# A change to a kernel

A Trainium2 kernel in Tile. Each change is traced through the code before it is run; then its result is given, and at the end why.

## The inputs

From the reference program:

~~~python
D_MODEL = 2048
BATCH = 1
SEQ = 256
DEPTH = 2
DEC_BATCH = 8
DEC_SEQ = 4
PAST_LEN = 2048
PAGE_SIZE = 128
N_MIXERS = 2
N_CONV_LAYERS = (DEPTH + 1) // 2
N_SSM_LAYERS = DEPTH // 2
N_META = 16
D_CONV = D_MODEL
CONV_WIDTH = 3
SSM_GROUP_WIDTH = 16
SSM_GROUPS = D_MODEL // SSM_GROUP_WIDTH
SSM_STATE = 64
D_FF = 4 * D_MODEL
NORM_EPS = 1e-6
kernel_name = "hybrid_shortconv_s5_decoder_step"
~~~

The reference program's inputs, by name, type and shape:

~~~text
x_prompt: float32 [1, 256, 2048]
x_sample: float32 [8, 4, 2048]
state_conv: float32 [1, 8, 2, 2048]
state_ssm_re: float32 [1, 8, 128, 64]
state_ssm_im: float32 [1, 8, 128, 64]
meta_tokens: float32 [16, 2048]
norm_mixer: float32 [2, 2048]
norm_mlp: float32 [2, 2048]
norm_final: float32 [2048]
conv_w_in: float32 [1, 2048, 6144]
conv_w: float32 [1, 3, 2048]
conv_w_out: float32 [1, 2048, 2048]
ssm_lambda_re: float32 [1, 128, 64]
ssm_lambda_im: float32 [1, 128, 64]
ssm_log_step: float32 [1, 128]
ssm_b_re: float32 [1, 128, 64, 16]
ssm_b_im: float32 [1, 128, 64, 16]
ssm_c_re: float32 [1, 128, 16, 64]
ssm_c_im: float32 [1, 128, 16, 64]
ssm_d: float32 [1, 2048]
ssm_glu_w_a: float32 [1, 2048, 2048]
ssm_glu_w_b: float32 [1, 2048, 2048]
mlp_w_up: float32 [2, 2048, 8192]
mlp_w_down: float32 [2, 8192, 2048]
~~~

## The kernel

This version passes the check below. Parts that the changes do not touch are left out, as marked.

~~~python
import math
from contextlib import ExitStack
import concourse.bass as bass
import concourse.tile as tile
from concourse import mybir
from concourse.masks import make_identity
F32 = mybir.dt.float32
F32R = mybir.dt.float32r
I32 = mybir.dt.int32
AF = mybir.ActivationFunctionType
ALU = mybir.AluOpType
PSUM = bass.MemoryType.PSUM
DRAM = bass.MemoryType.DRAM
P = 128
D = 2048
DFF = 8192
NT = D // P
NK = 76
NP = 68
NS = 8
NM = 4
NL = NK - NM
N0 = 4 * NK
N1 = 4 * NL
EPS = 1e-6
LOOK = 2
NRAW = 4
BGOFF = 14
ULAG = 2
WP = 15
EARLY = [(("b", 0), 2), (("a", 0), 2), (("b", 1), 2), (("a", 1), 4), (("b", 2), 6), (("a", 2), 8), (("b", 3), 12)]
LATE = EARLY + [(("a", 3), 0)]
PERSTEP = ((0, 0), (0, 0), (0, 1), (1, 1), (1, 1), (1, 1), (0, 1), (1, 1), (1, 1), (1, 1), (1, 1), (1, 0), (0, 1),
           (1, 1), (1, 1), (1, 0))
class WeightStream:
    def __init__(self, nc, pool, slots):
        self.nc, self.pool, self.slots = nc, pool, slots
        self.raw, self.split = {}, {}
        self.idx = 0
        self.ndma = 0
        self.nprep = 0
        self.limit = len(slots)
    def dma_to(self, n):
        while self.ndma < min(n, self.limit):
            r = self.pool.tile([P, 2, 512], F32, tag="raw", name="raw", bufs=NRAW)
            self.nc.sync.dma_start(out=r, in_=self.slots[self.ndma][0])
            self.raw[self.ndma] = r
            self.ndma += 1
    def prep_to(self, n):
        while self.nprep < min(n, self.limit):
            i = self.nprep
            self.dma_to(i + 1)
            r = self.raw.pop(i)
            hi = self.pool.tile([P, 2, 512], F32R, tag="whi", name="whi", bufs=3)
            lo = self.pool.tile([P, 2, 512], F32R, tag="wlo", name="wlo", bufs=3)
            self.nc.scalar.activation(out=hi, in_=r, func=AF.Copy)
            eng = self.nc.gpsimd if self.slots[i][1] == "pool" else self.nc.vector
            eng.tensor_tensor(out=lo, in0=r, in1=hi.bitcast(F32), op=ALU.subtract)
            self.split[i] = (hi, lo)
            self.nprep += 1
    def take(self):
        i = self.idx
        self.prep_to(i + LOOK + 1)
        self.dma_to(i + LOOK + 1 + NRAW)
        self.idx += 1
        return self.split.pop(i)
def build(ctx, tc, I, O, dbg=None):
    nc = tc.nc
    V, S, G, T = nc.vector, nc.scalar, nc.gpsimd, nc.tensor
    cp = ctx.enter_context(tc.tile_pool(name="cp", bufs=1))
    wp = ctx.enter_context(tc.tile_pool(name="wp", bufs=1))
    rp = ctx.enter_context(tc.tile_pool(name="rp", bufs=1))
    tp = ctx.enter_context(tc.tile_pool(name="tp", bufs=2))
    pp = ctx.enter_context(tc.tile_pool(name="pp", bufs=1, space=PSUM))
    dp = ctx.enter_context(tc.tile_pool(name="dp", bufs=1, space=DRAM))
    ctx.enter_context(tc.manual_schedule())
    banks = pp.tile([P, 4096], F32, name="banks")
    turn = [0]
    def psum():
        turn[0] += 1
        i = (turn[0] - 1) % 7
        return banks[:, i * 512:(i + 1) * 512]
    def psum1():
        return banks[:, 3584:4096]
    slots = []
    def wslot(w, k0, c0, eng="dve"):
        slots.append((w[k0 * P:(k0 + 2) * P, c0:c0 + 512].rearrange("(t p) c -> p t c", p=P), eng))
    def wgroup(w, kts, c0, eng="dve"):
        for k0 in range(kts[0], kts[-1] + 1, 2):
            wslot(w, k0, c0, eng)
    KALL = list(range(NT))
    def wmlp(l):
        up, down = I["mlp_w_up"][l], I["mlp_w_down"][l]
        for f in range(9):
            if f < 8:
                for mg in range(2):
                    wgroup(up, KALL, f * 1024 + mg * 512)
            if f > 0:
                for mg in range(4):
                    wgroup(down, list(range((f - 1) * 8, f * 8)), mg * 512)
    w_in = I["conv_w_in"][0]
    for mg in range(4):
        for off in (D, 2 * D, 0):
            wgroup(w_in, KALL, off + mg * 512)
    for mg in range(4):
        wgroup(I["conv_w_out"][0], KALL, mg * 512)
    wmlp(0)
    gname = {"a": "ssm_glu_w_a", "b": "ssm_glu_w_b"}
    for (n, mg), c in EARLY:
        wgroup(I[gname[n]][0], KALL[:c], mg * 512)
    for (n, mg), c in LATE:
        wgroup(I[gname[n]][0], KALL[c:], mg * 512)
    wmlp(1)
    W = WeightStream(nc, wp, slots)
    tasks = []
    bg = []
    heavy = [True]
    def later(fn, delay=1, front=False):
        if front:
            i = 0
            while i < len(tasks) and tasks[i][2]:
                i += 1
            tasks.insert(i, (W.idx + delay, fn, True))
        else:
            tasks.append((W.idx + delay, fn, False))
    pend = []
    def run_pend():
        p = pend[:]
        pend.clear()
        for f in reversed(p):
            f()
    def pop_tasks(n):
        run_pend()
        if tasks and tasks[0][2] and tasks[0][0] <= W.idx:
            tasks.pop(0)[1]()
            if heavy[0]:
                return
        k = 0
        i = 0
        while i < len(tasks) and k < n:
            if not tasks[i][2] and tasks[i][0] <= W.idx:
                tasks.pop(i)[1]()
                k += 1
            else:
                i += 1
    def flush():
        while tasks or pend:
            run_pend()
            if tasks:
                tasks.pop(0)[1]()
    def slot_order(si, last):
        if last:
            return [(m, kk) for m in range(4) for kk in range(2)]
        order = [(m, kk) for kk in range(2) for m in range(4 if si else 3)]
        if si == 0:
            order += [(3, 0), (3, 1)]
        return order
    def products(ps, kts, rhs, n):
        def mm(m, kk, si, hi, lo):
            xh, xl = rhs(kts[si + kk])
            o = ps[m][:, :n]
            wh, wl = hi[:, kk, m * P:(m + 1) * P], lo[:, kk, m * P:(m + 1) * P]
            T.matmul(out=o, lhsT=wh, rhs=xh, start=si == 0 and kk == 0, stop=False)
            T.matmul(out=o, lhsT=wh, rhs=xl, start=False, stop=False)
            T.matmul(out=o, lhsT=wl, rhs=xh, start=False, stop=si + 2 >= len(kts) and kk == 1)
        return mm
    def group(kts, rhs, n, rate=1, fast=False):
        ps = [psum() for _ in range(4)]
        mm = products(ps, kts, rhs, n)
        for si in range(0, len(kts), 2):
            while si == 0 and len(tasks) > 3 and tasks[3][2]:
                tasks.pop(0)[1]()
            run_pend()
            hi, lo = W.take()
            order = slot_order(si, si + 2 >= len(kts))
            for m, kk in order[:4]:
                mm(m, kk, si, hi, lo)
            pop_tasks(rate)
            for m, kk in order[4:]:
                mm(m, kk, si, hi, lo)
            if len(tasks) > 5 or fast:
                pop_tasks(rate)
            else:
                run_pend()
            if bg:
                f = bg[0]
                if hasattr(f, "__next__"):
                    if next(f, bg) is bg:
                        bg.pop(0)
                else:
                    bg.pop(0)
                    if f is not None:
                        it = f()
                        if hasattr(it, "__next__") and next(it, bg) is not bg:
                            bg.insert(0, it)
        return ps
    ident = cp.tile([P, P], F32, name="ident")
    ones = cp.tile([P, P], F32, name="ones")
    pv = cp.tile([P, P], F32, name="pv")
    a4 = cp.tile([P, 5, 64], F32, name="a4")
    h = cp.tile([P, NT, N0], F32, name="h")
    acc = cp.tile([P, N0], F32, name="acc")
    rstd = cp.tile([P, N0], F32, name="rstd")
    rstd2 = cp.tile([P, N0], F32, name="rstd2")
    one1 = cp.tile([P, 1], F32, name="one1")
    MIX, MLP, FIN, CONV = 0, 32, 64, 80
    def pcol(base, t):
        return pv[:, base + t:base + t + 1]
    V.memset(one1, 1.0)
    V.memset(ones, 1.0)
    make_identity(nc, ident)
    G.memset(acc, 0.0)
    def warm_pe(n):
        ps = psum1()
        for _ in range(n):
            T.matmul(out=ps[:, :P], lhsT=ones, rhs=ones, start=True, stop=True)
    warm_pe(4)
    wc = tp.tile([P, 1], F32, tag="warm", name="wc")
    S.activation(out=wc, in_=one1, func=AF.Sqrt)
    xin = rp.tile([P, 2 * 8 * N0], F32, tag="HID", name="xin", bufs=2)
    xin2 = rp.tile([P, 2 * 8 * N0], F32, tag="HID", name="xin2", bufs=2)
    xc = [xin[:, 0:4096].rearrange("p (j c) -> p j c", j=4), xin2[:, 0:4096].rearrange("p (j c) -> p j c", j=4)]
    big = rp.tile([P, 12000], F32, tag="BIG", name="big")
    vyr = rp.tile([P, 2304], F32, tag="VYR", name="vyr")
    past = big[:, 6400:6656].rearrange("p (t r) -> p t r", t=NT)
    ncv = big[:, 6656:6944].rearrange("p (t r) -> p t r", t=NT)
    meta = I["meta_tokens"].rearrange("(k j) d -> k j d", j=4)
    xpr = I["x_prompt"][0].rearrange("(k j) d -> k j d", j=4)
# ... lines 229 to 231 left out
    def load_xp(c, n):
        nc.sync.dma_start(out=xc[c // 1024][NM:NP, :, c % 1024:c % 1024 + n], in_=xpr[:, :, c:c + n])
# ... lines 234 to 256 left out
    def cols(ap, n):
        v = ap.rearrange("p (j k) -> p j k", j=4)
        return v[:, :, v.shape[2] - n // 4:]
    def square_acc(t, n, eng=None, first=None, tag="sq", late=False):
# ... lines 261 to 264 left out
        if eng is None:
            sq = tp.tile([P, N0], F32, tag=tag, name="sq")
# ... lines 267 to 269 left out
        def add():
            (eng if eng is not None and t < 10 else V).tensor_tensor(out=acc[:, :n], in0=acc[:, :n], in1=sq[:, :n], op=ALU.add)
        if late:
            pend.append(lambda: pend.append(add))
        elif eng is None:
            pend.append(add)
        else:
            add()
    def scale_hi(x, t, n, base):
        S.activation(out=cols(x[:, 0, t, :n], n), in_=cols(h[:, t, :], n), func=AF.Copy, scale=pcol(base, t))
    def scale_lo(x, t, n, base):
        V.scalar_tensor_tensor(out=cols(x[:, 1, t, :n], n), in0=cols(h[:, t, :], n), scalar=pcol(base, t),
                               in1=cols(x[:, 0, t, :n], n).bitcast(F32), op0=ALU.mult, op1=ALU.subtract)
    def norm_tile(x, t, n, base, eng=None):
        square_acc(t, n, eng)
        scale_hi(x, t, n, base)
        pend.append(lambda: scale_lo(x, t, n, base))
    def rsqrt_from(ps, s, y, out, then=None):
        V.tensor_scalar(out=s, in0=ps, scalar1=1.0 / D, scalar2=EPS, op0=ALU.mult, op1=ALU.add)
        S.activation(out=out, in_=s, func=AF.Sqrt)
        def rest():
            V.reciprocal(out=y, in_=out)
            V.tensor_tensor(out=out, in0=y, in1=y, op=ALU.mult)
            V.scalar_tensor_tensor(out=out, in0=out, scalar=-0.5, in1=s, op0=ALU.mult, op1=ALU.mult)
            V.scalar_tensor_tensor(out=out, in0=out, scalar=1.5, in1=y, op0=ALU.add, op1=ALU.mult)
            if then is not None:
                then()
        pend.append(rest)
    def make_rstd(n, then=None):
        ps = psum1()
        T.matmul(out=ps[:, :n], lhsT=ones, rhs=acc[:, :n], start=True, stop=True)
        s = tp.tile([P, N0], F32, tag="sq", name="ns")
        y = tp.tile([P, N0], F32, tag="sq", name="ny")
        rsqrt_from(ps[:, :n], s[:, :n], y[:, :n], rstd[:, :n], then)
    xs = rp.tile([P, 2, NT, N0], F32R, tag="XS", name="xs")
    def params():
        ps = psum1()
        T.transpose(out=ps[:, :32], in_=prow[:32], identity=ident[:32, :32])
        V.tensor_copy(out=pv[:, :32], in_=ps[:, :32])
    def params2():
        ps = psum1()
        T.transpose(out=ps[:, :96], in_=prow2[:96], identity=ident[:96, :96])
        pend.append(lambda: V.tensor_copy(out=pv[:, 32:], in_=ps[:, :96]))
    def load_x(t, ps):
        for j in range(4):
            T.transpose(out=ps[:, j * NK:(j + 1) * NK],
                        in_=xc[t // 8][:NK, j, (t % 8) * P:(t % 8 + 1) * P], identity=ident[:NK, :NK])
        return ps
    def load_cp(t, ps):
        V.tensor_copy(out=h[:, t, :], in_=ps[:, :N0])
        scale_hi(xs, t, N0, MIX)
    def load_tile(t):
        ps = load_x(t, psum1())
        def cp():
            load_cp(t, ps)
            pend.append(lambda: scale_lo(xs, t, N0, MIX))
        pend.append(cp)
    p8 = [load_x(0, psum())]
    params()
    load_cp(0, p8[0])
    for t in range(1, 4):
        p8.append(load_x(t, psum()))
        load_cp(t, p8[t])
        if t == 1:
# ... lines 334 to 337 left out
    for t in range(4, 8):
        p8.append(load_x(t, psum()))
    W.prep_to(3)
    load_cp(4, p8[4])
    def lo_of(*ts):
        pend.append(lambda: [scale_lo(xs, t, N0, MIX) for t in ts])
    def squares(t, n):
        for u in range(t, t + n):
            square_acc(u, N0, G, False)
# ... lines 347 to 352 left out
    def load_past():
        ps = psum1()
        for t in range(NT):
            T.transpose(out=ps[:, t * 16:(t + 1) * 16], in_=scv[:, t * P:(t + 1) * P], identity=ident[:16, :16])
        pend.append(lambda: V.tensor_copy(out=past, in_=ps[:, :256].rearrange("p (t r) -> p t r", t=NT)))
    def rstd_conv():
        make_rstd(N0, lambda: V.tensor_tensor(out=rstd2, in0=rstd, in1=rstd, op=ALU.mult))
    d_b = dp.tile([2, 64, P, 16], F32, name="d_b")
    d_c = dp.tile([2, 64, P, 80], F32, name="d_c")
    d_m1 = dp.tile([NT, 2, 64, 4, 2, 64], F32, name="d_m1")
    d_m2 = dp.tile([NT, 2, 64, 4, 2, 64], F32, name="d_m2")
    d_u = dp.tile([D, N0], F32, name="d_u")
    d_rot = dp.tile([NT, P, 12 * NP], F32, name="d_rot")
    d_t = dp.tile([4, 16, P, 16, 4], F32, name="d_t")
    def prep_tasks():
        L = []
# ... lines 369 to 371 left out
        MAGIC = 12582912.0
        TWO_PI_A, TWO_PI_B = 6.28125, 1.9340515136718750e-3
        TWO_PI_C = 2 * math.pi - TWO_PI_A - TWO_PI_B
        EXPC = [1.0 / math.factorial(k) for k in range(9)]
        def nat(i, n=64):
            return st["vy"][:, i * 64:i * 64 + n]
        def t_alloc():
            st["vy"] = rp.tile([P, 2304], F32, tag="VYR", name="nat")
            st["big"] = rp.tile([P, 12000], F32, tag="BIG", name="prep")
            bg_ = st["big"]
            G.dma_start(out=nat(0), in_=I["ssm_lambda_re"][0])
            G.dma_start(out=nat(1), in_=I["ssm_lambda_im"][0])
            G.dma_start(out=nat(2, 1), in_=I["ssm_log_step"].rearrange("o g -> g o"))
            G.dma_start(out=nat(30, 16), in_=I["ssm_d"][0].rearrange("(g c) -> g c", c=16))
            G.dma_start(out=nat(31, 16), in_=I["norm_mixer"][1].rearrange("(g c) -> g c", c=16))
            G.dma_start(out=bg_[:, 0:1024], in_=I["ssm_b_re"][0].rearrange("g p c -> g (p c)"))
            G.dma_start(out=bg_[:, 1024:2048], in_=I["ssm_b_im"][0].rearrange("g p c -> g (p c)"))
        L.append(t_alloc)
        L += [None] * 3
        def vexp(x, out, ta, tb, tcc):
# ... lines 392 to 405 left out
        def t_exp():
            yield from vexp(nat(2, 1), nat(3, 1), nat(4, 1), nat(5, 1), nat(6, 1))
            yield
            V.tensor_scalar(out=nat(7), in0=nat(0), scalar1=nat(3, 1), scalar2=None, op0=ALU.mult)
            yield from vexp(nat(7), nat(24), nat(4), nat(5), nat(6))
# ... lines 411 to 425 left out
        def cmul(o, a, b):
            t = nat(4)
            V.tensor_tensor(out=nat(o), in0=nat(a), in1=nat(b), op=ALU.mult)
            V.tensor_tensor(out=t, in0=nat(a + 1), in1=nat(b + 1), op=ALU.mult)
            V.tensor_tensor(out=nat(o), in0=nat(o), in1=t, op=ALU.subtract)
            V.tensor_tensor(out=nat(o + 1), in0=nat(a), in1=nat(b + 1), op=ALU.mult)
            V.tensor_tensor(out=t, in0=nat(a + 1), in1=nat(b), op=ALU.mult)
            V.tensor_tensor(out=nat(o + 1), in0=nat(o + 1), in1=t, op=ALU.add)
# ... lines 434 to 453 left out
        def t_wnorm():
            for o, n in ((st["big"][:, 0:1024], 64), (st["big"][:, 1024:2048], 64), (nat(30, 16), 1)):
                v = o.rearrange("g (p c) -> g p c", c=16)
                V.tensor_tensor(out=v, in0=v, in1=nat(31, 16).unsqueeze(1).to_broadcast([P, n, 16]), op=ALU.mult)
                if n > 1:
                    yield
        def t_pow():
            for o, a, b in ((10, 8, 8), (12, 10, 8), (14, 10, 10), (18, 16, 8), (20, 18, 8), (22, 20, 8)):
                cmul(o, a, b)
                if o != 22:
                    yield
        def t_a4():
            ps = psum1()
            for ri in range(2):
                T.transpose(out=ps[:64, ri * P:(ri + 1) * P], in_=nat(14 + ri), identity=ident)
            V.memset(nat(28, P), 0.0)
            for x in range(4):
                T.matmul(out=ps[32 * x:32 * x + 16, 256:256 + P], lhsT=nat(30, 16), rhs=ident, start=True, stop=True)
            yield
            for x in range(4):
                sl = slice(32 * x, 32 * x + 16)
                V.tensor_copy(out=nat(28, 32)[sl].rearrange("r (c s) -> r c s", s=4),
                              in_=ps[sl, 256:256 + P].rearrange("r (c x s) -> r c x s", x=4, s=4)[:, :, x, :])
                V.tensor_copy(out=nat(29, 16)[sl], in_=ident[sl, sl])
            yield
            for g2 in range(2):
                sl = slice(g2 * 64, g2 * 64 + 64)
                re = ps[:64, 0:P].rearrange("p (q g) -> p q g", g=2)[:, :, g2]
                im = ps[:64, P:2 * P].rearrange("p (q g) -> p q g", g=2)[:, :, g2]
                V.tensor_copy(out=a4[sl, 0, :], in_=re)
                V.tensor_copy(out=a4[sl, 1, :], in_=im)
        def t_unit():
            def unit(o, c, s_):
                V.tensor_tensor(out=nat(5), in0=nat(c), in1=nat(c), op=ALU.mult)
                V.tensor_tensor(out=nat(6), in0=nat(s_), in1=nat(s_), op=ALU.mult)
                V.tensor_tensor(out=nat(5), in0=nat(5), in1=nat(6), op=ALU.add)
                V.tensor_scalar(out=nat(5), in0=nat(5), scalar1=-0.5, scalar2=1.5, op0=ALU.mult, op1=ALU.add)
                V.tensor_tensor(out=nat(o), in0=nat(c), in1=nat(5), op=ALU.mult)
                V.tensor_tensor(out=nat(o + 1), in0=nat(s_), in1=nat(5), op=ALU.mult)
            unit(0, 26, 25)
            yield
            cmul(2, 0, 0)
            yield
            cmul(0, 2, 2)
            yield
            unit(0, 0, 1)
            V.tensor_tensor(out=nat(27), in0=nat(24), in1=nat(24), op=ALU.mult)
            V.tensor_tensor(out=nat(27), in0=nat(27), in1=nat(27), op=ALU.mult)
        def t_a4b():
            ps = psum1()
            for x, n in enumerate((27, 0, 1)):
                T.transpose(out=ps[:64, x * P:(x + 1) * P], in_=nat(n), identity=ident)
            yield
            for g2 in range(2):
                sl = slice(g2 * 64, g2 * 64 + 64)
                V.tensor_copy(out=a4[sl, 2:5, :],
                              in_=ps[:64, 0:3 * P].rearrange("p (x q g) -> p x q g", x=3, g=2)[:, :, :, g2])
        L += [t_exp, t_trig, t_abar]
        L.extend([t_wnorm, t_pow, None, t_a4, t_unit, t_a4b])
        def t_w(ri, tau):
            bg_ = st["big"]
            b = [bg_[:, x * 1024:(x + 1) * 1024].rearrange("g (p c) -> g p c", c=16) for x in range(2)]
            tmp = bg_[:, 2048:3072].rearrange("g (p c) -> g p c", c=16)
            wb = bg_[:, 3072:7168].rearrange("g (p t c) -> g p t c", t=4, c=16)
            e = [nat(16 + 2 * tau + x).unsqueeze(2).to_broadcast([P, 64, 16]) for x in range(2)]
            o = wb[:, :, tau, :]
            V.tensor_tensor(out=o, in0=b[ri], in1=e[0], op=ALU.mult)
            yield
            V.tensor_tensor(out=tmp, in0=b[1 - ri], in1=e[1], op=ALU.mult)
            yield
            V.tensor_tensor(out=o, in0=o, in1=tmp, op=ALU.subtract if ri == 0 else ALU.add)
        def t_wm(ri, tau):
            bg_ = st["big"]
            wb = bg_[:, 3072:7168].rearrange("g (p t c) -> g p t c", t=4, c=16)
            mb = bg_[:, 7168:11264].rearrange("g (j c p) -> g j c p", j=4, c=16)
            S.activation(out=mb[:, 3 - tau], in_=wb[:, :, tau, :].rearrange("g p c -> g c p"), func=AF.Copy)
        def t_wout(ri):
            bg_ = st["big"]
            G.dma_start(out=d_b[ri].rearrange("p g c -> g p c"),
                        in_=bg_[:, 3072:7168].rearrange("g (p t c) -> g p t c", t=4, c=16)[:, :, 0, :])
        def t_m1out(ri, a):
            for g in (2 * a, 2 * a + 1):
                G.dma_start(out=d_m1[:, g % 2, :, g // 2, ri, :],
                            in_=st["big"][g::8, 7168:11264].rearrange("t (x p) -> t x p", p=64))
        for ri in range(2):
            for tau in range(4):
                L.append(lambda ri=ri, tau=tau: t_w(ri, tau))
            L += [None]
            for tau in range(4):
                L.append(lambda ri=ri, tau=tau: t_wm(ri, tau))
            L += [None, lambda ri=ri: t_wout(ri)]
            L += [lambda ri=ri, a=a: t_m1out(ri, a) for a in range(4)]
            L += [None] * 6
        def t_cload():
            bg_ = st["big"] = rp.tile([P, 12000], F32, tag="BIG", name="prep2")
            G.dma_start(out=bg_[:, 0:1024], in_=I["ssm_c_re"][0].rearrange("g c p -> g (c p)"))
            G.dma_start(out=bg_[:, 1024:2048], in_=I["ssm_c_im"][0].rearrange("g c p -> g (c p)"))
        def t_cneg():
            bg_ = st["big"]
            S.activation(out=bg_[:, 1024:2048], in_=bg_[:, 1024:2048], func=AF.Copy, scale=-1.0)
        L.extend([t_cload, None, None, None, t_cneg])
        def cbuf(ri, hf):
            off = 4096 + ((ri * 2 + hf) % 2) * 2560
            return st["big"][:, off:off + 2560].rearrange("g (p x) -> g p x", p=32)
        def t_m2(ri, hf, i):
            bg_ = st["big"]
            ps_ = slice(hf * 32, hf * 32 + 32)
            c = [bg_[:, x * 1024:(x + 1) * 1024].rearrange("g (c p) -> g p c", c=16)[:, ps_, :] for x in range(2)]
            if i == 0:
                o = cbuf(ri, hf)[:, :, 0:16]
                S.activation(out=o, in_=c[ri], func=AF.Copy)
                return
            o = cbuf(ri, hf)[:, :, 16:80].rearrange("g p (c i) -> g p c i", i=4)[:, :, :, i - 1]
            tmp = bg_[:, 2048:2560].rearrange("g (p c) -> g p c", c=16)
            a = [nat(8 + 2 * (i - 1) + x)[:, ps_].unsqueeze(2).to_broadcast([P, 32, 16]) for x in range(2)]
            V.tensor_tensor(out=o, in0=c[ri], in1=a[0], op=ALU.mult)
            yield
            V.tensor_tensor(out=tmp, in0=c[1 - ri], in1=a[1], op=ALU.mult)
            yield
            V.tensor_tensor(out=o, in0=o, in1=tmp, op=ALU.add if ri == 0 else ALU.subtract)
        def t_m2out(ri, hf, a):
            cb = cbuf(ri, hf)
            ps_ = slice(hf * 32, hf * 32 + 32)
            if a == 0:
                G.dma_start(out=d_c[ri].rearrange("p g x -> g p x")[:, ps_, :], in_=cb)
            for g in (2 * a, 2 * a + 1):
                G.dma_start(out=d_m2[:, g % 2, ps_, g // 2, ri, :],
                            in_=cb[g::8, :, 16:80])
        for ri in range(2):
            for hf in range(2):
                for i in range(5):
                    L.append(lambda ri=ri, hf=hf, i=i: t_m2(ri, hf, i))
                    L += [None] * (i == 0)
                for a in range(4):
                    L.append(lambda ri=ri, hf=hf, a=a: t_m2out(ri, hf, a))
        L += [None] * 4
        def t_kalloc():
            st["big"] = rp.tile([P, 12000], F32, tag="BIG", name="prep3")
        def kld(c):
            off = (c % 2) * 1536
            b = st["big"]
            return (b[:, off:off + 256].rearrange("r (g c) -> r g c", g=16),
                    b[:, off + 256:off + 1536].rearrange("r (g x) -> r g x", g=16))
        def t_kload(c):
            wl, cl = kld(c)
            gs = slice(c * 16, c * 16 + 16)
            G.dma_start(out=wl, in_=d_b.rearrange("r p g c -> (r p) g c")[:, gs, :])
            G.dma_start(out=cl, in_=d_c.rearrange("r p g x -> (r p) g x")[:, gs, :])
        def toep(j):
            return st["big"][:, 3072 + j * 2048:5120 + j * 2048].rearrange("r (g e i) -> r g e i", e=16, i=4)
        def t_kmm(c):
            wl, cl = kld(c)
            wf = st["big"][:, (c % 2) * 1536:(c % 2) * 1536 + 272]
            ps = psum1()
            for s_ in range(4):
                for x in range(4):
                    g = x * 4 + s_
                    T.matmul(out=ps[32 * x:32 * x + 32, s_ * 80:(s_ + 1) * 80], lhsT=wf[:, g * 16:g * 16 + 32],
                             rhs=cl[:, g, :], start=True, stop=True)
            def ev():
                v = ps[:, :320].rearrange("r (s x) -> r s x", s=4)
                S.activation(out=toep(0)[:, c * 4:c * 4 + 4, :, 0], in_=v[:, :, 0:16], func=AF.Copy)
                S.activation(out=toep(0)[:, c * 4:c * 4 + 4, :, 1:4],
                             in_=v[:, :, 16:80].rearrange("r s (e i) -> r s e i", i=4)[:, :, :, 0:3], func=AF.Copy)
            pend.append(ev)
        def t_d():
            tmp = st["big"][:, 0:512].rearrange("r (g e) -> r g e", e=16)
            G.tensor_tensor(out=tmp, in0=nat(29, 16).unsqueeze(1).to_broadcast([P, 32, 16]),
                            in1=nat(28, 32).unsqueeze(2).to_broadcast([P, 32, 16]), op=ALU.mult)
            G.tensor_tensor(out=toep(0)[:, :, :, 0], in0=toep(0)[:, :, :, 0], in1=tmp, op=ALU.add)
            G.memset(st["big"][:, 5120:11264], 0.0)
        def t_shift(j):
            S.activation(out=toep(j)[:, :, :, j:4], in_=toep(0)[:, :, :, 0:4 - j], func=AF.Copy)
        def t_tout(j):
            dst = d_t[j].rearrange("c (k x s) e i -> c x k (s e i)", x=4, s=4)
            for x in range(4):
                G.dma_start(out=dst[:, x],
                            in_=toep(j)[32 * x:32 * x + 16].rearrange("r (k s) e i -> r k (s e i)", s=4))
        def rot_buf(u):
            return st["big"][:, 6656 + (u % 2) * 1632:6656 + (u % 2 + 1) * 1632]
        def t_rot(u):
            e = rot_buf(u).rearrange("p (q x k) -> p q x k", x=3, k=NP)
            t1, t2 = (st["big"][:, 9920 + i * 512:10432 + i * 512].rearrange("p (q x k) -> p q x k", q=8, x=2)
                      for i in range(2))
            G.memset(e[:, :, 0, 0:1], 1.0)
            G.memset(e[:, :, 1, 0:1], 0.0)
            V.tensor_copy(out=e[:, :, 0:2, 1], in_=a4[:, 3:5, u * 8:u * 8 + 8].rearrange("p x q -> p q x"))
            for n in (1, 2, 4, 8, 16, 32, 64):
                m = min(n, NP - 1 - n)
                src = e[:, :, 0:2, 1:1 + m]
                cn, sn = (e[:, :, x, n:n + 1].unsqueeze(2).to_broadcast([P, 8, 2, m]) for x in range(2))
                a, b = t1[:, :, :, :m], t2[:, :, :, :m]
                V.tensor_tensor(out=a, in0=src, in1=cn, op=ALU.mult)
                V.tensor_tensor(out=b, in0=src[:, :, ::-1], in1=sn, op=ALU.mult)
                if n == 32:
                    yield
                V.tensor_tensor(out=e[:, :, 0, n + 1:n + 1 + m], in0=a[:, :, 0], in1=b[:, :, 0], op=ALU.subtract)
                V.tensor_tensor(out=e[:, :, 1, n + 1:n + 1 + m], in0=a[:, :, 1], in1=b[:, :, 1], op=ALU.add)
                if n in (4, 8, 16):
                    yield
            S.activation(out=e[:, :, 2, :], in_=e[:, :, 1, :], func=AF.Copy, scale=-1.0)
        def t_rotout(u):
            G.dma_start(out=d_rot[2 * u:2 * u + 2].rearrange("t p x -> p t x"),
                        in_=rot_buf(u).rearrange("p (t x) -> p t x", t=2))
        L.append(t_kalloc)
        L += [lambda: t_kload(0), lambda: t_kload(1)]
        L += [None] * 12
        for c in range(8):
            L.append(lambda c=c: t_kmm(c))
            if c < 6:
                L.append(lambda c=c: t_kload(c + 2))
            L += [lambda c=c: t_rot(c), lambda c=c: t_rotout(c)]
        L += [t_d, lambda: t_tout(0)]
        for j in range(1, 4):
            L += [lambda j=j: t_shift(j), lambda j=j: t_tout(j)]
        return L
    ct = [big[:, i * 304:(i + 1) * 304] for i in range(4)]
    vx = [big[:, 1216 + i * 456:1216 + (i + 1) * 456].rearrange("p (b k) -> p b k", b=6) for i in range(4)]
    z = [None, None]
    def rhs_of(x):
        return lambda kt: (x[:, 0, kt, :], x[:, 1, kt, :])
    def rhs_hid(b):
        return lambda kt: (b[kt // 8][:, 0, kt % 8, :], b[kt // 8][:, 1, kt % 8, :])
    def split(src, dh, dl):
        S.activation(out=dh, in_=src, func=AF.Copy)
        pend.append(lambda: V.tensor_tensor(out=dl, in0=src, in1=dh.bitcast(F32), op=ALU.subtract))
    def ev_c(t, i, ps):
        if t < 4:
            S.activation(out=ct[i], in_=ps[:, :N0], func=AF.Copy)
        else:
            V.tensor_tensor(out=ct[i], in0=ps[:, :N0], in1=rstd2, op=ALU.mult)
    def ev_h(t, i, ps):
        v = vx[i]
        vn = v[:, 2:6, :].rearrange("p b k -> p (b k)")
        V.tensor_tensor(out=vn, in0=ps[:, :N0], in1=ct[i], op=ALU.mult)
        if t < 4:
            V.tensor_tensor(out=vn, in0=vn, in1=rstd2, op=ALU.mult)
        G.tensor_copy(out=v[:, 0:2, 1:NP], in_=v[:, 4:6, 0:NP - 1])
        G.memset(v[:, 0:2, 0:1], 0.0)
        G.tensor_copy(out=v[:, 0:2, NP:NK], in_=past[:, t, :].rearrange("p (b s) -> p b s", b=2))
        G.tensor_copy(out=ncv[:, t, :].rearrange("p (b k) -> p b k", b=2), in_=v[:, 4:6, NP - 1:NK])
    def taps(t, i):
        v = vx[i].rearrange("p b k -> p (b k)")
        c = ct[i]
        S.activation(out=c, in_=v[:, 0:N0], func=AF.Copy, scale=pcol(CONV, t))
        def rest():
            for w in (1, 2):
                V.scalar_tensor_tensor(out=c, in0=v[:, w * NK:w * NK + N0], scalar=pcol(CONV + 16 * w, t), in1=c,
                                       op0=ALU.mult, op1=ALU.add)
            V.tensor_tensor(out=c, in0=c, in1=rstd, op=ALU.mult)
        pend.append(rest)
    def ev_b(t, i, ps):
        c1 = tp.tile([P, N0], F32, tag="ea", name="c1")
        V.tensor_tensor(out=c1, in0=ps[:, :N0], in1=ct[i], op=ALU.mult)
        zt = z[t // 8]
        split(c1, zt[:, 0, t % 8, :], zt[:, 1, t % 8, :])
    for mg in range(4):
        for part in range(3):
            if mg == 0 and part == 0:
                later(rstd_conv, 7)
            ps = group(KALL, rhs_of(xs), N0, fast=mg == 0 and part == 0)
            if mg % 2 == 0 and part == 2:
                z[mg // 2] = rp.tile([P, 2, 8, N0], F32R, tag="HID", name="z", bufs=2)
            for i in range(4):
                t = mg * 4 + i
                if part == 0:
                    later(lambda t=t, i=i, p=ps[i]: ev_c(t, i, p), front=True)
                    if mg == 0 and i == 3:
                        later(params2)
                        later(load_past)
                elif part == 1:
                    later(lambda t=t, i=i, p=ps[i]: ev_h(t, i, p), front=True)
                    later(lambda t=t, i=i: taps(t, i), 2 + i)
                else:
                    later(lambda t=t, i=i, p=ps[i]: ev_b(t, i, p), front=True)
    def h_add(t, ps, n):
        hv = cols(h[:, t, :], n)
        V.tensor_tensor(out=hv, in0=hv, in1=cols(ps[:, :n], n), op=ALU.add)
    cvt = [None]
    def conv_state_out(c):
        if c == 0:
            cvt[0] = rp.tile([P, 2304], F32, tag="VYR", name="cvt")
        cv = cvt[0]
        ps = psum1()
        for t in range(4):
            T.transpose(out=ps[:18, t * P:(t + 1) * P], in_=ncv[:, c * 4 + t, :], identity=ident)
        def ev():
            S.activation(out=cv[:18, c * 512:(c + 1) * 512], in_=ps[:18, :512], func=AF.Copy)
            if c == 3:
                for b in range(2):
                    G.dma_start(out=O[2][0, 0, b:b + 1, :], in_=cv[b * 9:b * 9 + 1, :D])
                    G.dma_start(out=O[5][0, :, b, :], in_=cv[b * 9 + 1:b * 9 + 9, :D])
        pend.append(ev)
    xs_mlp = rp.tile([P, 2, NT, N0], F32R, tag="XS", name="xs_m0")
    def ev_out(x, t, ps, n, base):
        h_add(t, ps, n)
        norm_tile(x, t, n, base)
    bg += [None] * BGOFF + prep_tasks()
    for mg in range(4):
        ps = group(KALL, rhs_hid(z), N0)
        for i in range(4):
            later(lambda t=mg * 4 + i, p=ps[i]: ev_out(xs_mlp, t, p, N0, MLP), front=True)
        if mg == 0:
            for c in range(4):
                later(lambda c=c: conv_state_out(c))
    if dbg and dbg.get("stage") == 1:
        flush()
        nc.sync.dma_start(out=dbg["h"], in_=h)
        return
    def ev_up(hb, i, ps, n):
        zt = tp.tile([P, N0], F32, tag="ea", name="zt")
        V.tensor_tensor(out=zt[:, :n], in0=ps[:, :n], in1=rstd[:, :n], op=ALU.mult)
        at = tp.tile([P, N0], F32, tag="eb", name="at")
        V.scalar_tensor_tensor(out=at[:, :n], in0=zt[:, :n], scalar=0.0, in1=zt[:, :n], op0=ALU.max, op1=ALU.mult)
        split(at[:, :n], hb[:, 0, i, :n], hb[:, 1, i, :n])
    def mlp(x, n, base, last_ev):
        later(lambda: make_rstd(n), 5)
        hb = [None] * 8
        for f in range(9):
            if f < 8:
                hb[f] = rp.tile([P, 2, 8, N0], F32R, tag="HID", name="hid", bufs=2)
                for mg in range(2):
                    ps = group(KALL, lambda kt: (x()[:, 0, kt, :n], x()[:, 1, kt, :n]), n)
                    for i in range(4):
                        later(lambda b=hb[f], k=mg * 4 + i, p=ps[i]: ev_up(b, k, p, n), front=True)
            if f > 0:
                b = hb[f - 1]
                for mg in range(4):
                    ps = group(range(8), lambda kt: (b[:, 0, kt, :n], b[:, 1, kt, :n]), n)
                    for i in range(4):
                        t = mg * 4 + i
                        later(lambda t=t, p=ps[i]: h_add(t, p, n), front=True)
                        if f == 8 and mg == 3:
                            last_ev(t)
                    if f == 8 and mg < 3:
                        for i in range(4):
                            last_ev(mg * 4 + i)
    ssm = {}
    gh = [None, None]
    def ssm_alloc():
        xr = ssm["xr"] = rp.tile([P, 2 * NT * N0], F32, tag="XS", name="ssm_xr")
        vy = rp.tile([P, 2304], F32, tag="VYR", name="vy")
        b = ssm["big"] = rp.tile([P, 12000], F32, tag="BIG", name="ssm_big")
        ssm["m1"] = [xr[:, i * 512:(i + 1) * 512].rearrange("p (n m) -> p n m", m=64) for i in range(4)]
        ssm["m2"] = [xr[:, 2048 + i * 512:2560 + i * 512].rearrange("p (n m) -> p n m", m=64) for i in range(3)]
        ssm["tt"] = [xr[:, 3584 + i * 256:3840 + i * 256].rearrange("p (n m) -> p n m", m=64) for i in range(2)]
        ssm["rot"] = [xr[:, 4096 + i * 816:4096 + (i + 1) * 816] for i in range(3)]
        ssm["tmp"] = [xr[:, 6544 + i * 544:6544 + (i + 1) * 544] for i in range(3)]
        ssm["yt"] = [xr[:NK, 8176 + i * 512:8688 + i * 512] for i in range(2)]
        sel = ssm["sel"] = xr[:, 9200:9712].rearrange("p (j m) -> p j m", j=4)
        ssm["S"] = [vy[:, i * 608:(i + 1) * 608].rearrange("p (q r k) -> p q r k", q=4, r=2) for i in range(2)]
        ssm["rho"] = [vy[:, 1216 + i * 544:1760 + i * 544] for i in range(2)]
        ssm["sg"] = [vy[:, i * N1:(i + 1) * N1] for i in range(8)]
        ssm["part"] = b[:, 0:32 * N1].rearrange("p (a n) -> p a n", n=N1)
        ssm["U"] = b[:, 4608:4608 + 64 * NK].rearrange("p (q k) -> p q k", q=64)
        ssm["st"] = [b[:, 8064 + i * 512:8576 + i * 512] for i in range(2)]
        ssm["F0"] = b[:, 9472:10624].rearrange("p (s r q) -> p s r q", s=9, r=2)
        ssm["H0"] = b[:, 10624:11648].rearrange("p (s r q) -> p s r q", s=8, r=2)
        ssm["fin"] = [b[:, 9472:10624], b[:, 10624:11776]]
        G.memset(vy, 0.0)
        G.memset(sel, 0.0)
        for j in range(4):
            for g2 in range(2):
                G.memset(sel[:, j, g2 * 64 + j * 16:g2 * 64 + j * 16 + 16], 1.0)
        for t in range(2):
            load_m1(t)
            load_rot(t)
        load_m1(2)
        load_rot(2)
        for t in range(2):
            load_t(t)
            load_m2(t)
        load_m1(3)
        load_m2(2)
        ssm["h0"] = b[:, 0:1024].rearrange("p (r a x) -> p r a x", r=2, a=4)
        for ri, n in enumerate(("state_ssm_re", "state_ssm_im")):
            nc.sync.dma_start(out=ssm["h0"][:, ri],
                              in_=I[n][0].rearrange("(a b) (q g) p -> (b q) a (g p)", a=4, g=2))
    def ssm_h0(ri):
        ps = psum()
        for a in range(4):
            T.transpose(out=ps[:, a * P:(a + 1) * P], in_=ssm["h0"][:, ri, a, :], identity=ident)
        pv_ = ps[:, :512].rearrange("p (s q) -> p s q", s=NS)
        return lambda: S.activation(out=ssm["H0"][:, :, ri, :], in_=pv_, func=AF.Copy)
    def u_out(t):
        nc.sync.dma_start(out=d_u[t * P:(t + 1) * P, :], in_=h[:, t, :])
    def u_in(ta, tb):
        v = d_u.rearrange("(q g c) (j k) -> g j c q k", g=2, c=16, j=4)
        for g2 in range(2):
            for j in range(4):
                r = g2 * 64 + j * 16
                nc.sync.dma_start(out=ssm["U"][r:r + 16, ta * 4:tb * 4, :], in_=v[g2, j][:, ta * 4:tb * 4, :])
    HALF = (slice(0, 64), slice(64, 128))
    def load_m1(t):
        nc.sync.dma_start(out=ssm["m1"][t % 4], in_=d_m1[t].rearrange("g x q r p -> (g x) (q r) p"))
    def load_m2(t):
        nc.sync.dma_start(out=ssm["m2"][t % 3], in_=d_m2[t].rearrange("g x q r p -> (g x) (q r) p"))
    def load_t(t):
        for g2, g in enumerate(HALF):
            nc.sync.dma_start(out=ssm["tt"][t % 2][g],
                              in_=d_t.rearrange("j c g e i -> (j c) g (e i)")[:, t * 8 + g2:t * 8 + 8:2, :])
    def load_rot(t):
        nc.sync.dma_start(out=ssm["rot"][t % 3], in_=d_rot[t])
    xbank = [banks[:, o:o + 1024].rearrange("p (q x) -> p q x", q=4) for o in (2048, 1024)]
    ybank = [banks[:NK, 3072 + g * 512:3328 + g * 512] for g in range(2)]
    cbank = banks[:, 3072:3072 + N0].rearrange("p (i k) -> p i k", i=4)
    GBANK = (0, 1, 2, 3)
    def xst(t):
        return xbank[t == 1][:, :, 0:2 * NK].rearrange("p q (r k) -> p q r k", r=2)
    def st_m1(t):
        m = ssm["m1"][t % 4]
        x = xst(t)
        for q in range(4):
            for r in range(2):
                for g in HALF:
                    T.matmul(out=x[g, q, r, :], lhsT=m[g, q * 2 + r, :], rhs=ssm["U"][g, t * 4 + q, :],
                             start=True, stop=True)
        if t + 4 < NT:
            load_m1(t + 4)
    def v3(ap):
        return ap.rearrange("p (q r k) -> p q r k", q=4, r=2)
    def rot_of(t):
        e = ssm["rot"][t % 3].rearrange("p (q x k) -> p q x k", q=4, x=3)
        return e[:, :, 0:1, :].to_broadcast([P, 4, 2, NP]), e[:, :, 1:3, :]
    def st_samples(t):
        qs = slice(t * 4, t * 4 + 4)
        S.activation(out=ssm["F0"][:, 1:9, :, qs].rearrange("p s r q -> p q r s"), in_=xst(t)[:, :, :, NP:NK], func=AF.Copy)
        S.activation(out=ssm["S"][t % 2][:, :, :, NP:NK], in_=ssm["H0"][:, :, :, qs].rearrange("p s r q -> p q r s"),
                     func=AF.Copy)
    def rho_fill(t):
        S.activation(out=v3(ssm["rho"][t % 2])[:, :, :, 1:],
                     in_=a4[:, 2, t * 4:t * 4 + 4].unsqueeze(2).unsqueeze(3).to_broadcast([P, 4, 2, NP - 1]), func=AF.Copy)
# ... lines 886 to 906 left out
    def st_scan_samples():
        x, y = (s_.rearrange("p (s q) -> p s q", s=NS) for s_ in ssm["st"])
        src = ssm["H0"]
        ar, ai = (a4[:, k, :].unsqueeze(1).to_broadcast([P, NS, 64]) for k in (0, 1))
        for ri in range(2):
            d = ssm["F0"][:, 1:9, ri]
            G.tensor_tensor(out=x, in0=ar, in1=src[:, :, ri], op=ALU.mult)
            G.tensor_tensor(out=y, in0=ai, in1=src[:, :, 1 - ri], op=ALU.mult)
            G.tensor_tensor(out=x, in0=x, in1=y, op=ALU.subtract if ri == 0 else ALU.add)
            G.tensor_tensor(out=d, in0=d, in1=x, op=ALU.add)
    def st_t(t):
        for q in range(4):
            for g2, g in enumerate(HALF):
                T.matmul(out=ybank[g2][:, q * 64:(q + 1) * 64], lhsT=ssm["U"][g, t * 4 + q, :], rhs=ssm["tt"][t % 2][g, q, :],
                         start=q == 0, stop=False)
        if t + 2 < NT:
            load_t(t + 2)
    def st_y(t):
        for n in range(8):
            q, r = n // 2, n % 2
            for g2, g in enumerate(HALF):
                T.matmul(out=ybank[g2][:, q * 64:(q + 1) * 64], lhsT=ssm["S"][t % 2][g, q, r, :], rhs=ssm["m2"][t % 3][g, n, :],
                         start=False, stop=n == 7)
        if t + 3 < NT:
            load_m2(t + 3)
        y = ssm["yt"][t % 2].rearrange("k (i q g e) -> k g i q e", i=4, q=4, g=2)
        for g2 in range(2):
            S.activation(out=y[:, g2], in_=ybank[g2].rearrange("k (q e i) -> k i q e", q=4, i=4), func=AF.Copy)
    ready = [0]
    def st_c(t):
        y = ssm["yt"][t % 2].rearrange("k (i x) -> k i x", i=4)
        for i in range(4):
            T.transpose(out=cbank[:, i, :], in_=y[:, i, :], identity=ident[:NK, :NK])
        gt = tp.tile([P, N0], F32, tag="eb", name="gt")
        S.activation(out=gt[:, :N1].rearrange("p (i k) -> p i k", i=4), in_=cbank[:, :, NM:], func=AF.Gelu_apprx_tanh)
        gt_hi, gt_lo = g_at(t)
        S.activation(out=gt_hi, in_=gt[:, :N1], func=AF.Copy)
        def lo():
            V.tensor_tensor(out=gt_lo, in0=gt[:, :N1], in1=gt_hi.bitcast(F32), op=ALU.subtract)
            ready[0] = t + 1
        return lo
    def g_at(t):
        if gh[t // 8] is None:
            gh[t // 8] = rp.tile([P, NT, N1], F32R, tag="HID", name=f"g{t // 8}", bufs=2)
        return gh[t // 8][:, t % 8, :], gh[t // 8][:, 8 + t % 8, :]
    def warm_table(func):
        w = tp.tile([P, 1], F32, tag="warm", name="warm")
        S.activation(out=w, in_=one1, func=func)
    alloc_done = [False]
    def ssm_pre(t):
        def sa():
            if not alloc_done[0]:
                ssm_alloc()
                alloc_done[0] = True
            square_acc(t, N0, tag="ea" if t % 2 else "sq", late=t > 11)
            if t == 5:
                warm_table(AF.Sqrt)
            u_out(t)
            if t == 7:
                later(lambda: u_in(0, 8), ULAG, True)
        later(sa, 1, t > 11)
# ... lines 968 to 985 left out
    def scale_u(t):
        u = ssm["U"][:, t * 4:t * 4 + 4, :]
        V.tensor_tensor(out=u, in0=u, in1=rT.unsqueeze(1).to_broadcast([P, 4, NK]), op=ALU.mult)
    part = ssm["part"]
    pslot = {g: i for i, (g, c) in enumerate(LATE)}
    def rhs_g(kt):
        return g_at(kt)
    nbank = [0]
    def early():
        for (n, mg), c in EARLY:
            kts = KALL[:c]
            ps = []
            for _ in range(4):
                k = GBANK[nbank[0] % 4]
                nbank[0] += 1
                ps.append(banks[:, k * 512:(k + 1) * 512])
            mm = products(ps, kts, rhs_g, N1)
            for si in range(0, c, 2):
# ... lines 1004 to 1012 left out
        for _ in range(4):
            k = GBANK[nbank[0] % 4]
            nbank[0] += 1
            first.append(banks[:, k * 512:(k + 1) * 512])
        mm = products(first, kts, rhs_g, N1)
        for si in range(0, len(kts), 2):
# ... lines 1019 to 1022 left out
    def warm_pe0(n):
        for _ in range(n):
            T.matmul(out=banks[:, 0:P], lhsT=ones, rhs=ones, start=True, stop=True)
# ... lines 1026 to 1029 left out
    def run_slots(n):
        while n and need[0] is not None and need[0] <= ready[0]:
            need[0] = next(work, None)
            n -= 1
        return n
# ... lines 1035 to 1070 left out
    def fin_tr(a):
        ps = psum1()
        n = 4 if a < 2 else 1
        for s in range(n):
            T.transpose(out=ps[:, s * P:(s + 1) * P], in_=fin[0][:, (a * 4 + s) * P:(a * 4 + s + 1) * P], identity=ident)
        S.activation(out=fin[1][:, a * 512:a * 512 + n * P], in_=ps[:, :n * P], func=AF.Copy)
        if a == 2:
            fv = fin[1].rearrange("r (s x) -> r s x", s=9)
            for ri in range(2):
                rows = slice(ri * 64, ri * 64 + 64)
                G.dma_start(out=O[3 + ri][0, 0].rearrange("(q g) p -> q (g p)", g=2), in_=fv[rows, 0, :])
                G.dma_start(out=O[6 + ri][0].rearrange("s (q g) p -> q s (g p)", g=2), in_=fv[rows, 1:9, :])
# ... lines 1083 to 1086 left out
    def ev_gb(mg, i, ps, pt):
        sg = ssm["sg"][(mg % 2) * 4 + i]
        V.tensor_tensor(out=pt, in0=pt, in1=ps[:, :N1], op=ALU.add)
        S.activation(out=sg, in_=pt, func=AF.Sigmoid)
    def ev_ga(mg, i, ps, pt):
        t = mg * 4 + i
        sg = ssm["sg"][(mg % 2) * 4 + i]
        if pt is not None:
            V.tensor_tensor(out=pt, in0=pt, in1=ps[:, :N1], op=ALU.add)
        V.tensor_tensor(out=sg, in0=sg, in1=ps[:, :N1] if pt is None else pt, op=ALU.mult)
        hv = cols(h[:, t, :], N1)
        V.tensor_tensor(out=hv, in0=hv, in1=cols(sg, N1), op=ALU.add)
        tasks.append((W.idx, lambda: norm_l1(t), False))
    def norm_l1(t):
        if xs_l1[0] is None:
            xs_l1[0] = rp.tile([P, 2, NT, N0], F32R, tag="XS", name="xs_m1")
        norm_tile(xs_l1[0], t, N1, MLP + 16)
# ... lines 1104 to 1109 left out
    def fin_ev(t):
        def fe():
            if "xf" not in fb:
                fb["xf"] = rp.tile([P, 2 * NT * N0], F32, tag="XS", name="xf")
                fb["out"] = rp.tile([P, 12000], F32, tag="BIG", name="yout")
                warm_table(AF.Sqrt)
            square_acc(t, N1, tag="ea" if t % 2 else "sq", late=t > 11)
            S.activation(out=cols(fb["xf"][:, t * N1:(t + 1) * N1], N1), in_=cols(h[:, t, :], N1), func=AF.Copy,
                         scale=pcol(FIN, t))
        later(fe, 1, t > 11)
# ... lines 1120 to 1145 left out
_INS = ["x_prompt", "x_sample", "state_conv", "state_ssm_re", "state_ssm_im", "meta_tokens",
# ... lines 1147 to 1149 left out
_OUTS = [(1, 256, D), (8, 4, D), (1, 1, 2, D), (1, 1, 128, 64), (1, 1, 128, 64),
         (1, 8, 2, D), (1, 8, 128, 64), (1, 8, 128, 64)]
def kernel(**inputs):
# ... lines 1153 to 1157 left out
    for n in _INS:
        a = np.ascontiguousarray(inputs[n])
        arrays[f"in_{n}"] = a
        ins[n] = nc.dram_tensor(f"in_{n}", a.shape, mybir.dt.from_np(a.dtype), kind="ExternalInput").ap()
    for i, s in enumerate(_OUTS):
        outs.append(nc.dram_tensor(f"out_{i}", s, F32, kind="ExternalOutput").ap())
# ... lines 1164 to 1168 left out
~~~

## The check

Each version is built for the chip and then run in the instruction-level simulator with its race detector on. The run must end, and the outputs must be finite and agree with the reference within bounds. A version can fail by a data race, a semaphore race, a deadlock, NaN or inf, wrong values, a read of memory that it has not written, or a refusal by the build. The simulator fills memory that was never written with NaN and refuses most reads of bytes that still belong to an earlier tile. Tile gives a tile its slot at its first write; tiles of one tag take their slots in the order in which the code first writes them, while other ready work may be reordered; a deadlock over slots is found when the kernel is built. The race detector takes semaphore waits and drains, with what follows from them, as order. Queue order serves between TensorE's matmuls and transposes, except in the row-tile case below; on another engine it does not order a compute instruction's write after an earlier compute instruction's read, whatever the distance. It also counts as data races, when nothing orders them, two engines on one PSUM bank and 32-partition quadrant, reads included; two matmuls from different row tiles of one tiling mode into one bank and quadrant; and two Pool instructions in which different Q7 cores both read or both write the same 16 partitions, the cores being counted from each operand's start partition. A wait on an engine's compute instruction covers its earlier compute instructions. Most reads of SBUF or PSUM bytes last written under another tensor's name are refused, padding included.

## Change 1, to the kernel above

~~~diff
--- before.py
+++ after.py
@@ -25,7 +25,7 @@
 EPS = 1e-6
 LOOK = 2
 NRAW = 4
-BGOFF = 14
+BGOFF = 4
 ULAG = 2
 WP = 15
 EARLY = [(("b", 0), 2), (("a", 0), 2), (("b", 1), 2), (("a", 1), 4), (("b", 2), 6), (("a", 2), 8), (("b", 3), 12)]
@@ -660,9 +660,12 @@
         L += [None] * 12
         for c in range(8):
             L.append(lambda c=c: t_kmm(c))
-            if c < 6:
-                L.append(lambda c=c: t_kload(c + 2))
-            L += [lambda c=c: t_rot(c), lambda c=c: t_rotout(c)]
+            L.append(lambda c=c: t_rot(c))
+            def t_io(c=c):
+                t_rotout(c)
+                if c < 6:
+                    t_kload(c + 2)
+            L.append(t_io)
         L += [t_d, lambda: t_tout(0)]
         for j in range(1, 4):
             L += [lambda j=j: t_shift(j), lambda j=j: t_tout(j)]
~~~

### Trace

1. The hunks.
 - `BGOFF` goes from 14 to 4. It sets the number of `None` entries ahead of `prep_tasks()` in `bg`, and so the slot at which `t_alloc` takes tags VYR and BIG.
 - In the chunk loop, `t_kload(c + 2)` moves from right after `t_kmm(c)` to after `t_rot(c)`, merged with `t_rotout(c)` into `t_io`. It touches `kld(c % 2)`, `rot_buf(c % 2)`, `d_rot`, `d_b`, `d_c`, and it changes the length of the list.

2. Second hunk: callability. `t_io(c=c)` has a default and is called as `f()`, so c is bound per trip. It returns None, so `hasattr(it, "__next__")` is false and nothing is reinserted. `t_rot` is a generator and is exhausted before `t_io` is popped, because `bg[0]` stays the generator until `next(f, bg) is bg`. The `S.activation` that writes x=2 of `e` is therefore issued before `t_rotout`.

3. Second hunk: data. At c=0, `t_kmm(0)` reads columns 0..1535 and `t_io` reloads them for chunk 2. `t_kmm(1)` reads 1536..3071, loaded by the initial `t_kload(1)`. `t_kmm(2)` comes after `t_io(0)` in code. At c=5, chunk 7 goes to buffer 1 after `t_kmm(5)`; c=6 and c=7 load nothing. Each buffer is reloaded after its reader and before its next reader, inside the one tile `prep3`, where Tile tracks the dependencies. The window `wf` of 272 columns stays inside 256 + 1280 loaded ones. `rot_buf` starts at 6656, past both load buffers. Entries per chunk fall from 4 to 3 for c<6 and stay 3 for c=6 and 7. Closed.

4. First hunk: when does `t_alloc` run? `bg += [None] * BGOFF + prep_tasks()` stands just before the `conv_w_out` groups. Each `group(KALL, ...)` runs 16/2 = 8 slot steps, and each step handles one `bg` entry. Steps 1 to 4 pop the Nones, so step 5 of mg=0 calls `t_alloc`. Formerly it was step 15, the seventh step of mg=1.

5. Who else uses tag VYR? `conv_state_out(0)` makes `cvt[0] = rp.tile([P, 2304], F32, tag="VYR", name="cvt")`. It is queued by `if mg == 0: for c in range(4): later(...)`, placed after `ps = group(...)` has returned, so after step 8. It cannot run before step 9. Under the old offset, could the four calls fit before step 15? Four front `ev_out` tasks go first, then the remaining steps of mg=1 give the rest, at one or two pops each. The old order was `cvt`, then `nat`. Now `nat` is made and written at step 5 by `G.dma_start(out=nat(0), ...)`, and `cvt` is first written later, by `S.activation(out=cv[:18, ...])`.

6. Pool `rp` has bufs=1 and the VYR tiles do not pass bufs, so there is one slot. The order of first writes is now `nat`, then `cvt`. `cvt` needs the release of `nat`, and that release depends on every accessor of `nat`. Do they all precede `cvt` in code? No: `t_pow`, `t_a4` (`T.transpose(... in_=nat(14 + ri) ...)`), `t_w`, `t_m2` and `t_d` are issued many slots later. `t_alloc` plus three Nones alone carries the list to step 8, so even `t_exp` begins at step 9.

7. Can those later accessors still finish while `cvt` waits? Under `manual_schedule` the `cvt` activation sits in the ScalarE queue, which the Trainium skill states is strict FIFO. Behind it stand the `S.activation(out=hi, in_=r, func=AF.Copy)` of following weight slots. Only 3 `whi` slots exist, so the matmuls of later slots soon need those. TensorE starts matmuls in program order, and the transposes of `nat(14)` in `t_a4` come after such matmuls. So `cvt` waits for `nat`'s release, the release waits for the transpose, the transpose for matmuls, the matmuls for `hi`, and `hi` stands behind `cvt`. That is a cycle on printed lines.

8. Tag BIG has the same inversion. `conv_state_out` reads `ncv`, a view of the first `big`, while `prep` takes the single BIG slot at step 5 with `G.dma_start(out=bg_[:, 0:1024], ...)`. The release of `big` depends on the four sets of `ncv` transposes issued from step 9 on. Is this a cycle alone? The Pool DMA would wait for PE work that need not wait for Pool, so it may resolve. It adds to VYR: the first prep load waits for all the transposes, whose evacuation is the blocked `cvt` write through `psum1`.

9. Could it show instead as a read of another tile's bytes? `cvt` is written before its own DMAs read it, and slots are handed over by release, so the slot wait comes first. The bodies of `t_trig` and `vexp` are left out, but step 7 does not need them.

10. Weighing: the chunk-loop reordering holds. The offset of 4 puts `nat` ahead of `cvt` on a one-slot tag while `nat` lives far beyond, and this holds on every schedule. The forecast is a deadlock over slots, found when the kernel is built.

Verdict before the run: it deadlocks (chance of passing: 4 in 100).

### Result

The version deadlocked.

~~~text
DeadlockException: Deadlock detected!
Tile prep_3583 (needed by I-3589, InstDMACopy from kernel.py::387) is waiting for a slot of tag 'BIG' of pool 'rp' (bufs=1); all of that tag's slots are held by big_99.
Tile cvt_3789 (needed by I-3806, InstActivation from kernel.py::744) is waiting for a slot of tag 'VYR' of pool 'rp' (bufs=1); all of that tag's slots are held by nat_3582.
Tile raw_3815 (needed by I-3816, InstDMACopy from kernel.py::46) is waiting for a slot of tag 'raw' (without tag= or offset=, a tile's tag is its name) of pool 'wp' (bufs=4); all of that tag's slots are held by raw_3655, raw_3689, raw_3735, raw_3775.
If the tiles on a line above must be live at the same time, raise bufs= for their tag or give some of them another tag.
  line 1167, in kernel: with tile.TileContext(nc) as tc, ExitStack() as ctx:
~~~

## Trying a fix

Steps 5 to 7 found it: `BGOFF = 4` lets `nat_3582` hold VYR before `cvt_3789` is written. `prep_3583`, waiting for `big_99`, is step 8's inversion; the four held `raw` slots behind `raw_3815` are backed-up weights. All `cvt` work must precede `t_alloc`.

~~~diff
--- before.py
+++ after.py
@@ -753,11 +753,10 @@
         norm_tile(x, t, n, base)
     bg += [None] * BGOFF + prep_tasks()
+    for c in range(4):
+        later(lambda c=c: conv_state_out(c))
     for mg in range(4):
-        ps = group(KALL, rhs_hid(z), N0)
+        ps = group(KALL, rhs_hid(z), N0, fast=mg == 0)
         for i in range(4):
             later(lambda t=mg * 4 + i, p=ps[i]: ev_out(xs_mlp, t, p, N0, MLP), front=True)
-        if mg == 0:
-            for c in range(4):
-                later(lambda c=c: conv_state_out(c))
     if dbg and dbg.get("stage") == 1:
         flush()
~~~

Before step 1 one `ev_b` runs, then two in step 1, the fourth and chunk 0 in step 2, chunks 1 and 2 in step 3, chunk 3 and its evacuation in step 4. `t_alloc` follows in step 5, so both tags keep their order. `fast` supplies the second pop. The main risk is the earlier prep: `t_a4` or `t_a4b` holds the `psum1` bank across yields, and `make_rstd` could fall between them; left-out yields decide that. Chance of passing: 76 in 100.

The patched version passed the check.

The run confirms that finishing the four `conv_state_out` tasks ahead of `t_alloc` cures the deadlock, with `BGOFF = 4` and the merged chunk loop kept; the patched version was not run on a chip. The feared `psum1` overlap did not show, though where `t_a4` falls was a guess at left-out yields. No order beyond the need is added. The slack is as before the change: chunk 3 is evacuated in step 4, directly before step 5, as it was in step 14, directly before step 15.

## Why change 1 failed

First writes take slots in code order, and a slot passes on only when every accessor of its tile is done. The check's statement gives the first half; the second is Tile's rule for releases, and the message's held slots fit it. VYR and BIG have one slot each.

Step 8 weighs BIG alone; with VYR held as well, the two tags close a circle. `nat` is released only after its last accessor, and one of them is `t_wnorm`, which multiplies `st["big"]` by `nat(31, 16)` and so needs `prep`. `prep` waits for the first `big`, which the `ncv` transposes still read. Those for c=1 to 3 reuse the `psum1()` bank, which the blocked `cvt` activation has to evacuate, and that activation waits for `nat`.

Before the change, the offset of 14 put `t_alloc` at step 15, after the conv-state work had been issued.

On a chip. The build stops while the instructions are being ordered, so no program exists and nothing reaches a chip.

The trace in hindsight. The forecast was right. Steps 4 to 6 decided it: step 5 of 8 for `t_alloc`, step 9 at the earliest for `cvt`, one VYR slot, and `nat` accessed long afterwards. The recounts of 8 steps per group, of step 15 as the seventh step of mg=1, and of 4 list entries falling to 3 all hold.

Step 8's "PE work that need not wait for Pool" is said of BIG alone, and no run tests that case. It does not hold in this version, where the transposes for c=1 to 3 wait through `cvt` and `nat` for the Pool load of `prep`. BIG on the message's list shows a wait, not a cycle of BIG by itself. Step 3's reading of the chunk loop agrees with the passing run of the patched version, which keeps that hunk, though no run tested it alone.

To carry over. When a change moves the start of a background list, compare the slot step at which it first writes each tag whose slots it shares with the steps at which foreground tasks first write that tag or last touch its old tile.
